# A change to a kernel

A Trainium2 kernel in raw Bass. Each change is traced through the code before it is run; then its result is given, and at the end why.

## The inputs

From the reference program:

~~~python
D_MODEL = 1024
BATCH = 1
SEQ = 256
DEPTH = 2
BLOCK = 128
EPS = 1e-6
NEG = -1e30
MLA_HEADS = 8
MLA_Q_RANK = 256
MLA_KV_RANK = 128
MLA_NOPE = 64
MLA_ROPE = 32
MLA_V = 64
MLA_WIDTH = MLA_HEADS * MLA_V
ROPE_THETA = 10000.0
SWA_HEADS = 8
SWA_KV_HEADS = 2
SWA_GROUP = SWA_HEADS // SWA_KV_HEADS
SWA_HEAD_DIM = 64
SWA_WINDOW = 128
SWA_WIDTH = SWA_HEADS * SWA_HEAD_DIM
SWA_KV_WIDTH = SWA_KV_HEADS * SWA_HEAD_DIM
DIFF_HEADS = 4
DIFF_HEAD_DIM = 64
DIFF_WIDTH = DIFF_HEADS * 2 * DIFF_HEAD_DIM
REL_BUCKETS = 32
REL_MAX_DIST = 128
REL_HEADS = SWA_HEADS + DIFF_HEADS
N_BRANCH = 3
IN_SPLITS = (MLA_Q_RANK, MLA_KV_RANK, MLA_ROPE, MLA_WIDTH,
             SWA_WIDTH, SWA_KV_WIDTH, SWA_KV_WIDTH, SWA_WIDTH,
             DIFF_WIDTH, DIFF_WIDTH, DIFF_WIDTH, DIFF_WIDTH,
             N_BRANCH * D_MODEL)
IN_COLS = sum(IN_SPLITS)
DEPTH_2 = 1
GRID_W = 64
CTX_LEN = 256
NA_HEAD_DIM = 64
N_NA_HEADS = (D_MODEL // 2) // NA_HEAD_DIM
NA_WIN_H = 8
NA_WIN_W = 16
def setup_inputs(seed=0):
    out = dict(first_inputs(seed))
    for name, value in second_inputs(seed + 1).items():
        if name != "x":
            out[name + "_2"] = value
    return out
def setup_inputs(seed=0):
    import zlib
    import numpy as np
    out = dict(_drawn_inputs(seed))
    spreads = {}
    factors = {'g_q': 2.696, 'sink': 8.0, 'g_post2_2': 4.34, 'na_rpb_2': 7.704}
    for name, (base, spread) in spreads.items():
        noise = np.random.default_rng([zlib.crc32(name.encode()), seed]).standard_normal(out[name].shape)
        drawn = base * np.exp(spread * noise) if base else spread * noise
        out[name] = jnp.asarray(drawn.astype(out[name].dtype))
    for name, factor in factors.items():
        out[name] = (out[name] * factor).astype(out[name].dtype)
    return out
~~~

## The kernel

This version passes the check below. Parts that the changes do not touch are left out, as marked.

~~~python
from contextlib import ExitStack
import math
import numpy as np
import concourse.bass as bass
from concourse import mybir
ALU = mybir.AluOpType
ACT = mybir.ActivationFunctionType
F32 = mybir.dt.float32
U32 = mybir.dt.uint32
AX_X = mybir.AxisListType.X
P = 128
D = 1024
# ... lines 13 to 18 left out
SPLIT = dict(cq=256, ckv=128, kr=32, za=512, qb=512, kb=128, vb=128, zb=512, qc=512, kc=512, vc=512, zc=512, g=3 * D)
# ... lines 20 to 32 left out
def layer_loads():
# ... lines 34 to 45 left out
    chunk("w_in", D, COL["kc"], 512)
# ... lines 47 to 64 left out
def layer_jobs():
    i = 0
    jobs = [("vc", 0, (i, i + 2)), ("vc", 1, (i, i + 2)), ("cq", 0, (i + 1, i + 3))]
    i += 4
    jobs += [("qb", 0, (i, i + 1)), ("qb", 1, (i, i + 1))]
    i += 2
    jobs += [("kb", 0, (i, i + 1)), ("vb", 0, (i, i + 1))]
    i += 2
    uq, qc, ukv, kc = (i,), (i + 1, i + 2), (i + 3,), (i + 4, i + 5)
    i += 6
    jobs += [("qr", 0, uq), ("qn", 0, uq), ("qc", 0, qc), ("qn", 1, uq), ("qc", 1, qc), ("kn", 0, ukv),
             ("kc", 0, kc), ("kn", 1, ukv), ("kc", 1, kc), ("v", 0, ukv), ("v", 1, ukv)]
    for z in range(3):
        jobs += [("z", 2 * z, (i, i + 1)), ("z", 2 * z + 1, (i, i + 1))]
        i += 4 if z < 2 else 2
    jobs += [("gate", n, ()) for n in range(2)]
    for g in range(6):
        jobs += [("g", 2 * g, (i, i + 1)), ("g", 2 * g + 1, (i, i + 1))]
        i += 2
        if g < 4:
            jobs.append(("ada", g, (i, i + 1)))
            i += 2
        if 1 <= g < 5:
            jobs.append(("modT", g - 1, ()))
    for b in range(3):
        for j in range(4):
            jobs.append(("wo", 4 * b + j, (i + j // 2,)))
        i += 2
    for t in range(2):
        jobs += [("wout", 2 * t + c, (i + 2 * c, i + 2 * c + 1)) for c in range(2)]
    i += 4
    assert i == NLOAD
    return jobs
JOBS = layer_jobs()
NJOB = len(JOBS)
BANKS = 3
FIRST_FILL = next(n for n, j in enumerate(JOBS) if j[0] == "z")
FIRST_WO = next(n for n, j in enumerate(JOBS) if j[0] == "wo")
JOB_OF = {}
for _n, _j in enumerate(JOBS):
    JOB_OF[_j[0], _j[1]] = _n
MIDDLE = JOBS[JOB_OF["qr", 0]:FIRST_FILL]
UQ_LOAD = next(i for i, load in enumerate(LOADS) if load[0] == "w_uq")
GATE_LOADS = {i: 1 + (r > 0) for i, (name, r, _, _, _) in enumerate(LOADS) if name == "mods_now"}
LAST_USER = {}
for _n, _j in enumerate(JOBS):
    for _i in _j[2]:
        LAST_USER[_i] = _n
UNITS = [("swa", h, 0) for h in range(8)] + [("diff", h, c) for h in range(4) for c in range(2)] + [("mla", h, 0) for h in range(8)]
NU = len(UNITS)
TURN = {}
for _u, _x in enumerate(UNITS):
    if not (_x[0] == "diff" and _x[2] == 0):
        TURN[_u] = len(TURN)
NTURN = len(TURN)
# ... lines 120 to 126 stand in the diff
EARLY = {0: 4, 1: 7}
KEYS_LOADS, KV_LAST = (1, 3), 3
def turn_of(l, i):
    return EARLY[i] if l == 0 and i in EARLY else MOD_LOADS + l * NLOAD + i
WHOLE = (0, 1, 2, 3)
def share(jobs, first, last, parts, t):
    pieces = []
    for j in range(first, last):
        cost = {"ada": 1 / 3, "mod": 1 / 3, "modT": 1 / 10, "modT2": 1 / 10, "gate": 1 / 10, "gate3": 1 / 10}.get(jobs[j][0])
        pieces += [(j, WHOLE, cost)] if cost else [(j, (k,), 1 / 4) for k in WHOLE]
    work = np.cumsum([p[2] for p in pieces])
    part = (np.ceil(work / work[-1] * parts - 1e-9) - 1).astype(int)
    mine = {}
    for (j, quarters, _), p in zip(pieces, part):
        if p == t:
            mine[j] = mine.get(j, ()) + quarters
    return list(mine.items())
def finished(shares):
    return [j for j, quarters in shares if 3 in quarters]
def fill_shares(t):
    return share(JOBS, FIRST_FILL, FIRST_WO, TICKS, t)
def fill_jobs(t):
    return finished(fill_shares(t))
def tile_of(u):
    kind, h, _ = UNITS[u]
    if kind == "swa":
        return h // 2, h % 2 == 1
    if kind == "diff":
        return 4 + h, True
    return 8 + h // 2, h % 2 == 1
def pv_after(tile):
    return 2 * (tile + 1) if tile < 4 else 8 + tile - 3 if tile < 8 else 12 + 2 * (tile - 7)
def turns_upto(u):
    return sum(1 for x in TURN if x <= u)
def bucket(rel):
    n = np.abs(rel)
    nf = np.maximum(n, 1).astype(np.float32)
    large = 8 + (np.log(nf / np.float32(8)) / np.float32(math.log(16.0)) * np.float32(8)).astype(np.int32)
    return np.where(rel > 0, 16, 0) + np.where(n < 8, n, np.minimum(large, 15))
def shape_constants():
    parts, later = {}, {}
    parts["ident"] = np.eye(P, dtype=np.float32)
    parts["ones"] = np.ones((P, P), np.float32)
    pos = np.arange(S, dtype=np.float32)
    inv = np.float32(10000.0) ** (-np.arange(0, ROPE, 2, dtype=np.float32) / np.float32(ROPE))
    ang = (pos[:, None] * inv[None, :]).astype(np.float32)
    cos, sin = np.cos(ang).T, np.sin(ang).T
    first = np.zeros((P, 1), np.float32)
    first[::32] = 1.0
    parts["first"] = first
    parts["fold"] = np.tile(np.eye(ROPE, dtype=np.float32), (4, 1))
    parts["eps"] = np.full((P, 1), EPS, np.float32)
    parts["half"] = np.full((P, 4), -0.5, np.float32)
    parts["cos32"] = np.concatenate([cos, cos] * 4).astype(np.float32)
# ... lines 181 to 214 left out
def na_onehot():
    qc, kc = np.arange(64)[:, None], np.arange(64)[None, :]
    dc = np.clip(kc - qc + 15, 0, 30)
    w0 = np.clip(qc - 8, 0, 48)
    out = np.zeros((32, 64, 64), np.float32)
    inside = (kc >= w0) & (kc < w0 + 16)
    out[np.where(inside, dc, 0), qc, kc] = inside
# ... lines 222 to 234 left out
    def __init__(self, sem, per=0, base=0):
        self.sem, self.per, self.base, self.l, self.n = sem, per, base, 0, 0
# ... lines 237 to 249 left out
IN2 = {k: 512 * i for i, k in enumerate(("qn", "kn", "vn", "qh", "zf", "zb", "ih", "gh"))}
ORDER2 = ("kn", "vn", "qn", "qh", "zf", "zb", "gh", "ih")
# ... lines 252 to 279 left out
def second_jobs():
# ... lines 281 to 298 left out
    jobs += [("gate2", n, ()) for n in range(2)] + [("tq", n, i["qn"]) for n in range(2)]
# ... lines 300 to 356 left out
    for n, (_, kind, i) in enumerate(loads):
# ... lines 358 to 368 left out
def blocks_kernel(nc, A, out):
    scr_t5 = nc.dram_tensor("t5_rows", (12, 32, REL), F32, kind="Internal").ap()
    scr_na = nc.dram_tensor("na_rows", (120, 4096), F32, kind="Internal").ap()
    with ExitStack() as ctx:
        arena = ctx.enter_context(nc.sbuf_tensor("arena", [P, 53200], F32))
        psum = ctx.enter_context(nc.psum_tensor("banks", [P, 8, 512], F32))
# ... lines 375 to 469 left out
        TB, OB, MB = psum[:, 5, :], psum[:, 6, :], psum[:, 7, :]
        OBv = view(OB, 2, S)
        ring_full = [sem(f"ring_full{i}") for i in range(RING)]
        job_done = Signal(sem("product_done"), NJOB)
# ... lines 474 to 531 left out
        def made(l, j):
            return (l + 1) * NJOB + j + 1
# ... lines 534 to 573 left out
        def turn_over(pe, outp, n, w=512):
            for _ in range(n):
                pe.matmul(outp[:, 0:w], ident, cst[:, 0:w], start=True, stop=True)
        @block.sync
        def _(sp):
# ... lines 579 to 593 left out
            first_mods(MODS_B[0], 1, 0)
            sp.wait_ge(job_done.sem, made(0, FIRST_MODS.index(("ada", 0)) - PRE))
            first_mods(MODS_B[1], 1, 1)
            load(0, 1)
            sp.wait_ge(job_done.sem, made(0, FIRST_MODS.index(("ada", 2)) - PRE))
            first_mods(MODS_B[2], 3, 0)
            first_mods(MODS_B[3], 3, 1)
            for l in range(LAYERS):
                for i in range(2 if l == 0 else 0, NLOAD):
                    if l == 0 and i < 8:
                        if turn_of(0, i) - RING in MODS_B:
                            sp.wait_ge(sum_read.sem, sum_read.at(0, MODS_B.index(turn_of(0, i) - RING) + 1))
                        else:
                            sp.wait_ge(part_done.sem, part_done.at(0, 1 if turn_of(0, i) - RING == EARLY[0] else 2))
                    elif i - RING in GATE_LOADS:
                        half_read = gate_read if GATE_LOADS[i - RING] == 1 else gate_sum
                        sp.wait_ge(half_read.sem, half_read.at(l, 2))
                    elif i - RING in KEYS_LOADS:
                        sp.wait_ge(ckv_done.sem, ckv_done.at(l, 1))
                    elif i >= RING:
                        sp.wait_ge(job_done.sem, made(l, LAST_USER[i - RING]))
                    else:
                        sp.wait_ge(job_done.sem, made(l - 1, LAST_USER[i - RING + NLOAD]))
                    load(l, i)
        @block.tensor
        def _(pe):
            pe.wait_ge(const_in, 32)
            pe.wait_ge(pro_c.sem, pro_c.at(0, 3))
            def bias_tables(half):
                for g in range(4):
                    r = slice(32 * g, 32 * g + 32)
                    pe.matmul((*SB, TB, OB)[g][0:120, :], TAB[r, 12:132], NAH[r, 512 * half:512 * half + 512],
                              start=True, stop=True).then_inc(pro_pe.sem, pro_pe.up())
            def turned(l, t, hf):
                pe.wait_ge(xn_ready.sem, xn_ready.at(l, t + 1))
                for i in range(4):
                    c = S * t + P * (i % 2)
                    mm = pe.transpose(XT[2 * hf + i // 2][:, c:c + P], xnv[:, t, (4 * hf + i) * P:(4 * hf + i) * P + P], ident)
                mm.then_inc(x_turned.sem, x_turned.up())
            def x_columns(l, k):
                pe.wait_ge(x_cols_a.sem, x_cols_a.at(l, k))
                pe.wait_ge(x_cols_v.sem, x_cols_v.at(l, k))
            for j, (kind, c) in enumerate(FIRST_MODS, -PRE):
                b = bank_of(0, j)
                pe.wait_ge(reader(0, j), free(0, j))
                if kind == "ada":
                    for h in range(2):
                        i = MODS_A[c + h]
                        pe.wait_ge(ring_full[i % RING], 16)
                        for k in range(4):
                            mm = pe.matmul(b[32 * k:32 * k + 32, :], cav[:, 4 * h + k, :], ring[:, i % RING, 512 * k:512 * k + 512],
                                           start=h == 0, stop=h == 1)
                else:
                    rows_job = FIRST_MODS.index(("ada", c)) - PRE
                    pe.wait_ge(reader(0, rows_job), taken(0, rows_job))
# ... lines 649 to 657 stand in the diff
                def slot(i):
                    if i not in waited:
                        waited.add(i)
                        pe.wait_ge(ring_full[turn_of(l, i) % RING], 16 * (turn_of(l, i) // RING + 1))
                    _, _, k, _, w = LOADS[i]
                    return view(ring[:, turn_of(l, i) % RING, 0:k * w], k, w)
                def pair(b, i0, c0, rhs, quarters=WHOLE):
                    for q_ in quarters:
                        i = q_ // 2
                        for kt in range(4 * (q_ % 2), 4 * (q_ % 2) + 4):
                            w = slot(i0 + kt // 4)[:, kt % 4, c0 + i * P:c0 + i * P + P]
                            mm = pe.matmul(b[:, i * S:i * S + S], w, rhs[:, kt, :], start=kt == 0, stop=kt == 7)
                    return mm
                def one(outp, i0, cols, rhs):
                    for kt in range(8):
                        mm = pe.matmul(outp, cols(slot(i0 + kt // 4)[:, kt % 4, :]), rhs[:, kt, :], start=kt == 0, stop=kt == 7)
                    return mm
                def job(j, quarters=WHOLE):
                    kind, n, loads = JOBS[j]
                    b = bank_of(l, j)
                    if 0 in quarters:
                        pe.wait_ge(reader(l, j), free(l, j))
                    if kind == "ada":
                        for h in range(2):
                            for k in range(4):
                                mm = pe.matmul(b[32 * k:32 * k + 32, :], cav[:, 4 * h + k, :], slot(loads[h])[:, k, :],
                                               start=h == 0, stop=h == 1)
                    elif kind == "modT":
                        pe.wait_ge(reader(l, JOB_OF["ada", n]), taken(l, JOB_OF["ada", n]))
                        for i in range(4):
                            c = 512 * (n % 2) + i * P
                            mm = pe.transpose(b[:, i * P:i * P + P], mrow[:, c:c + P], ident)
                    elif kind == "gate":
                        pe.wait_ge(gate_sum.sem, gate_sum.at(l, n + 1))
                        mm = pe.matmul(b, C("ones"), gate_acc[:, 512 * n:512 * n + 512], start=True, stop=True)
                    elif kind in ("qb", "qc", "kc"):
                        mm = pair(b, loads[0], n * 256, hTv)
                    elif kind == "kb":
                        mm = one(b[:, 0:S], loads[0], lambda w: w[:, 0:P], hTv)
                    elif kind == "vb":
                        for t in range(2):
                            for kt in range(8):
                                mm = pe.matmul(b[:, t * P:t * P + P], hTv[:, kt, t * P:t * P + P],
                                               slot(loads[0] + kt // 4)[:, kt % 4, P:2 * P], start=kt == 0, stop=kt == 7)
                    elif kind in ("qr", "qn"):
                        if kind == "qr":
                            pe.wait_ge(misc_read.sem, misc_read.at(l, 1))
                            pe.wait_ge(uq_ready.sem, uq_ready.at(l, 1))
                        w = view(uq_rope if kind == "qr" else uq_nope, 2, 256 if kind == "qr" else 512)
                        for i in range(2):
                            c = (2 * n + i) * P
                            for k in range(2):
                                mm = pe.matmul(b[:, i * S:i * S + S], w[:, k, c:c + P], cqv[:, k, :], start=k == 0, stop=k == 1)
                    elif kind == "kn":
                        w = slot(loads[0])
# ... lines 713 to 733 left out
                    elif kind == "wout":
                        t, c = divmod(n, 2)
                        if n == 0:
                            for i in range(4):
                                pe.wait_ge(reader(l, JOB_OF["wo", 8 + i]), taken(l, JOB_OF["wo", 8 + i]))
# ... lines 739 to 743 left out
                def diff_values(t, kts):
                    j = JOB_OF["vc", t]
# ... lines 746 to 754 left out
                def latent_queries(kts):
                    j = JOB_OF["cq", 0]
# ... lines 757 to 773 left out
                    if 7 in kts:
                        mm.then_inc(ckv_done.sem, ckv_done.up())
                    return mm
                def scores(u):
                    if u >= 2:
                        pe.wait_ge(exp_done.sem, exp_done.at(l, u))
                    for t in range(2):
                        a = slice(t * P, t * P + P)
                        for i in range(2):
                            kind, h, c = UNITS[u + i]
                            r = slice(64 * i, 64 * i + 64)
                            if kind == "swa":
                                q_, k_ = qbv[r, h // 2, a], kbv[r, (h // 4) ^ i, :]
                            elif kind == "diff":
                                q_, k_ = qcv[r, h, a], kcv[r, h, :]
                            else:
                                q_, k_ = qav[0:QK, h, a], kav[0:QK, h, :]
                            mm = pe.matmul(SB[i][:, t * S:t * S + S], q_, k_, start=True, stop=True)
                            if t == 1:
                                mm.then_inc(s_done.sem, s_done.up())
                def turn(u):
                    n = TURN[u]
                    pe.wait_ge(pn_done.sem, pn_done.at(l, u + 1))
                    pe.wait_ge(pt_done.sem, pt_done.at(l, n))
                    for kt in range(2):
                        for t in range(2):
                            mm = pe.transpose(TB[:, kt * S + t * P:kt * S + t * P + P],
                                              Ev[:, u % 3, t * S + kt * P:t * S + kt * P + P], ident)
                    mm.then_inc(t_done.sem, t_done.up())
                def values(u):
                    m, _ = tile_of(u)
                    pe.wait_ge(pt_done.sem, pt_done.at(l, TURN[u] + 1))
                    if m >= 2:
                        pe.wait_ge(o_read.sem, o_read.at(l, m - 1))
                    both = (u,) if UNITS[u][0] == "diff" else (u - 1, u)
                    for kt in range(2):
                        for x_ in both:
                            kind, h, _ = UNITS[x_]
                            n, half = TURN[x_], x_ % 2
                            rows = slice(0, P) if kind == "diff" else slice(64 * half, 64 * half + 64)
                            v_ = (vbv[:, kt, 64 * (h // 4):64 * (h // 4) + 64] if kind == "swa" else
                                  vcv[:, kt, h * P:h * P + P] if kind == "diff" else vmv[:, kt, h * 64:h * 64 + 64])
                            mm = pe.matmul(OBv[rows, m % 2, :], v_, pTv[:, n % 2, kt * S:kt * S + S], start=kt == 0, stop=kt == 1)
                            if kt == 1:
                                mm.then_inc(pv_done.sem, pv_done.up())
                if l == 0:
                    front, back = range(4), range(4, 8)
                    x_columns(0, 1)
                    diff_values(0, front)
                    x_columns(0, 2)
                    diff_values(1, front).then_inc(part_done.sem, part_done.up())
                    latent_queries(front)
                    latent_keys(front).then_inc(part_done.sem, part_done.up())
                    for n in range(2):
                        pe.wait_ge(sum_read.sem, sum_read.at(0, 2 * n + 2))
# ... lines 829 to 835 stand in the diff
                    diff_values(1, back)
                    latent_queries(back)
                    pe.wait_ge(tables_in, 160)
                    pe.matmul(MB[0:12, :], TAB[0:33, 0:12], T5[0:33, :], start=True, stop=True).then_inc(pro_pe.sem, pro_pe.up())
                    latent_keys(back)
                else:
                    x_columns(l, 2)
                    diff_values(0, range(7))
                    for hf in range(2):
                        turned(l, 1, hf)
                    diff_values(0, range(7, 8))
                    x_columns(l, 4)
                    diff_values(1, range(8))
                    latent_queries(range(8))
                    latent_keys(range(8))
                if l == 0:
                    pe.wait_ge(pro_v.sem, pro_v.at(0, 1))
                pe.wait_ge(misc_read.sem, misc_read.at(l, 0))
                job(JOB_OF["qb", 0])
                pe.wait_ge(sq_ready.sem, sq_ready.at(l, 1))
                for i in range(3):
                    mm = pe.matmul(MB[:, S * (i // 2):S * (i // 2) + S], ones, E[:, i * S:i * S + S], start=i != 1, stop=i != 0)
                mm.then_inc(misc_done.sem, misc_done.up())
                pe.wait_ge(ckv_read.sem, ckv_read.at(l, 1))
                pe.matmul(SB[0][NOPE:QK, 0:S], C("fold"), root, start=True, stop=True).then_inc(ckv_done.sem, ckv_done.up())
                if l == 0:
                    pe.wait_ge(ckv_read.sem, ckv_read.at(l, 2))
                    bias_tables(0)
                job(JOB_OF["qb", 1])
                if l == 0:
                    pe.wait_ge(pro_v.sem, pro_v.at(0, 5))
                    bias_tables(1)
                job(JOB_OF["kb", 0])
                job(JOB_OF["vb", 0])
                pe.wait_ge(kb_ready.sem, kb_ready.at(l, 1))
                for i in range(2):
                    mm = pe.matmul(bank_of(l, JOB_OF["kb", 0])[64 * i:64 * i + 64, S:2 * S], ident[:, 64 - 64 * i:P - 64 * i],
                                   kbv[:, 0, :], start=True, stop=True)
                mm.then_inc(kb_swapped.sem, kb_swapped.up())
                for j in range(JOB_OF["qr", 0], FIRST_FILL):
                    job(j)
                for j in range(FIRST_FILL - BANKS, FIRST_FILL):
                    pe.wait_ge(reader(l, j), taken(l, j))
                for t in range(TICKS):
                    if t < NU and t % 2 == 0:
                        scores(t)
                    if t - 1 in TURN:
                        turn(t - 1)
                    if t >= 11 and (t - 11) % 2 == 0 and (t - 11) // 2 < 4:
                        h = (t - 11) // 2
                        pe.wait_ge(sq_ready.sem, sq_ready.at(l, 2 + h))
                        pe.wait_ge(misc_read.sem, misc_read.at(l, 1))
                        if h >= 1:
                            pe.wait_ge(head_root.sem, head_root.at(l, h))
                        pe.matmul(MB[:, 0:S], ones, th[:, 512:512 + S], start=True, stop=True).then_inc(misc_done.sem, misc_done.up())
# ... lines 891 to 894 left out
                for j in range(FIRST_WO, NJOB):
                    if j == NJOB - 1 and l + 1 < LAYERS:
                        for hf in range(2):
                            turned(l + 1, 0, hf)
# ... lines 899 to 901 left out
        def _(act):
# ... lines 903 to 910 left out
            for j, (kind, c) in enumerate(FIRST_MODS, -PRE):
                if kind == "ada":
                    act.wait_ge(job_done.sem, made(0, j))
# ... lines 914 to 925 left out
            for l in range(LAYERS):
                enter("act", l)
                def copy_job(j, outp, inp, func=ACT.Copy, **kw):
                    act.wait_ge(job_done.sem, made(l, j))
# ... lines 930 to 932 left out
                for t in range(2):
                    j = JOB_OF["vc", t]
# ... lines 935 to 937 left out
                j = JOB_OF["cq", 0]
# ... lines 939 to 945 left out
                act.wait_ge(reader(l, JOB_OF["cq", 0]), taken(l, JOB_OF["cq", 0]))
                nc.scalar.activation(E[:, 0:2 * S], cq, ACT.Square, scale=256 ** -0.5).then_inc(a_own.sem, a_own.up())
                nc.scalar.activation(E[:, 2 * S:3 * S], ckv, ACT.Square, scale=P ** -0.5).then_inc(sq_ready.sem, sq_ready.up())
                for n in range(2):
                    j = JOB_OF["qb", n]
                    copy_job(j, qbT[:, 512 * n:512 * n + 512], bank_of(l, j))
                    if n == 0:
# ... lines 953 to 955 left out
                        nc.scalar.activation(qrope, MB, ACT.Ln, bias=C("eps")).then_inc(a_own.sem, a_own.up())
# ... lines 957 to 966 left out
                j = JOB_OF["vb", 0]
                copy_job(j, vb, bank_of(l, j)[:, 0:2 * P])
                for kind, n, _ in MIDDLE:
                    j = JOB_OF[kind, n]
# ... lines 971 to 975 left out
                    elif kind in ("qn", "kn"):
                        heads = (qav if kind == "qn" else kav)[0:NOPE, 4 * n:4 * n + 4, :]
                        act.wait_ge(job_done.sem, made(l, j))
# ... lines 979 to 996 left out
                for t in range(TICKS):
# ... lines 998 to 1007 left out
                    for j in fill_jobs(t):
                        kind, n, _ = JOBS[j]
                        if kind in ("modT", "gate"):
                            continue
                        act.wait_ge(job_done.sem, made(l, j))
# ... lines 1013 to 1016 left out
                        elif kind == "ada":
# ... lines 1018 to 1028 left out
                    if t >= 11 and (t - 11) % 2 == 0 and (t - 11) // 2 < 4:
# ... lines 1030 to 1033 left out
                        nc.scalar.activation(root, MB[:, 0:S], ACT.Ln, bias=C("eps")).then_inc(a_own.sem, a_own.up())
                        act.wait_ge(a_own.sem, a_own.last())
                        nc.scalar.activation(root, root, ACT.Exp, scale=-0.5).then_inc(head_root.sem, head_root.up())
                act.wait_ge(pv_done.sem, pv_done.at(l, NTURN))
                if l < LAYERS - 1:
                    act.dma_start(lv, A["lvecs"][l + 1]).then_inc(lv_in, 16)
                else:
                    act.wait_ge(job_done.sem, made(l, JOB_OF["modT", 3]))
                    act.dma_start(cxv, A["ctx_2"][0].rearrange("(t p) d -> p t d", p=P)).then_inc(cx_in, 16)
                    act.dma_start(cst2, A["consts2"]).then_inc(cst2_in, 16)
                    act.dma_start(row2_b, A["b_mod_2"][:, 2 * D:3 * D].to_broadcast([P, D])).then_inc(row_in, 16)
                    act.dma_start(row2_g, A["g_post1_2"].to_broadcast([P, D])).then_inc(row_in, 16)
                    act.wait_ge(cx_in, 16)
                    for t in range(2):
                        nc.scalar.activation(cxs[:, D * t:D * t + D], cxv[:, t, :], ACT.Square, accum_out=css[:, t:t + 1]).then_inc(cxq.sem, cxq.up())
                for t in range(2):
                    for c in range(2):
                        n = 2 * t + c
                        j = JOB_OF["wout", n]
                        act.wait_ge(job_done.sem, made(l, j))
                        nc.scalar.activation(E[:, 512 * n:512 * n + 512] if n < 3 else th[:, 0:512], bank_of(l, j), ACT.Square,
                                             scale=0.5, accum_out=s4[:, n:n + 1]).then_inc(ysq.sem, ysq.up())
                        if n == 2 and l + 1 < LAYERS:
                            act.wait_ge(ab_ready.sem, ab_ready.at(l + 1, 1))
                            for hf in range(2):
                                x_column(l + 1, 0, hf, hf + 1)
                    act.wait_ge(xup.sem, xup.at(l, t + 1))
                    nc.scalar.activation(xnv[:, t, :], xv[:, t, :], ACT.Square, accum_out=xss[:, t:t + 1]).then_inc(xsq.sem, xsq.up())
                if l + 1 < LAYERS:
                    for hf in range(2):
                        x_column(l + 1, 1, hf, hf + 3)
                leave("act")
        @block.gpsimd
        def _(pool):
            minus_half = C("half")
            def x_root(b, t):
                pool.wait_ge(xmq.sem, xmq.at(b, t + 1))
                nc.gpsimd.tensor_tensor(xrs[:, t:t + 1], xms[:, t:t + 1], minus_half[:, 0:1], ALU.pow).then_inc(xrt.sem, xrt.up())
            pool.wait_ge(const_in, 32)
            for t in range(2):
                x_root(0, t)
            pool.wait_ge(sum_read.sem, sum_read.at(0, 4))
            pool.dma_start(TAB[0:33, 0:12], A["t5_tab"]).then_inc(tables_in, 16)
            pool.dma_start(T5[0:33, :], A["t5_hot"]).then_inc(tables_in, 16)
            for g in range(4):
                pool.dma_start(TAB[32 * g:32 * g + 32, 12:132], A["na_tab"]).then_inc(tables_in, 16)
                pool.dma_start(NAH[32 * g:32 * g + 32, :], A["na_hot"][:, 1024 * g:1024 * g + 1024]).then_inc(tables_in, 16)
            pool.wait_ge(pro_v.sem, pro_v.at(0, 1))
            pool.dma_start(scr_t5, T5S[0:12, :].unsqueeze(1).to_broadcast([12, 32, REL])).then_inc(t5_out, 16)
            for l in range(LAYERS):
                enter("pool", l)
                pool.wait_ge(misc_done.sem, misc_done.at(l, 1))
                at_ = turn_of(l, UQ_LOAD)
                pool.wait_ge(ring_full[at_ % RING], 16 * (at_ // RING + 1))
                uq = ring[:, at_ % RING, 0:1536].rearrange("p (k h c) -> p k h c", k=2, h=MLA_H)
                nc.gpsimd.tensor_copy(uq_rope.rearrange("p (k h c) -> p k h c", k=2, h=MLA_H), uq[:, :, :, NOPE:])
                nc.gpsimd.tensor_copy(uq_nope.rearrange("p (k h c) -> p k h c", k=2, h=MLA_H),
# ... lines 1091 to 1097 stand in the diff
                if l == LAYERS - 1:
                    pool.wait_ge(cxm.sem, cxm.at(0, 1))
                    nc.gpsimd.tensor_tensor(crs, cms, minus_half[:, 0:2], ALU.pow).then_inc(cxr.sem, cxr.up())
                for t in range(2):
                    pool.wait_ge(yms.sem, yms.at(l, t + 1))
                    nc.gpsimd.tensor_tensor(rs[:, t:t + 1], ms[:, t:t + 1], minus_half[:, 0:1], ALU.pow).then_inc(yrs.sem, yrs.up())
                    x_root(l + 1, t)
                leave("pool")
        @block.vector
        def _(dve):
            nc.vector.memset(cact, 0.0).then_inc(zeroed.sem, zeroed.up())
            dve.wait_ge(zeroed.sem, zeroed.last())
            dve.wait_ge(pro_a.sem, pro_a.at(0, 1))
            nc.vector.tensor_scalar(silc, silc, 1.0, None, ALU.add).then_inc(zeroed.sem, zeroed.up())
            dve.wait_ge(zeroed.sem, zeroed.last())
            nc.vector.reciprocal(silc, silc).then_inc(zeroed.sem, zeroed.up())
            dve.wait_ge(zeroed.sem, zeroed.last())
            nc.vector.tensor_tensor(cav[:, :, 0], silc[:, 0:8], V("c"), ALU.mult).then_inc(pro_c.sem, pro_c.up())
            nc.vector.tensor_tensor(cav[:, :, 1], silc[:, 8:16], V("c2"), ALU.mult).then_inc(pro_c.sem, pro_c.up())
            nc.vector.tensor_tensor(cav[:, :, 2], silc[:, 16:24], V("cc2"), ALU.mult).then_inc(pro_c.sem, pro_c.up())
            def gated(l, t, c, j):
                a = slice(512 * c, 512 * c + 512)
                nc.vector.tensor_tensor(xnv[:, t, a], bank_of(l, j), G1[:, a], ALU.mult).then_inc(reader(l, j), 1)
            def x_mean(b, t):
                dve.wait_ge(xsq.sem, xsq.at(b, t + 1))
                nc.vector.tensor_scalar(xms[:, t:t + 1], xss[:, t:t + 1], 1.0 / D, EPS, ALU.mult, ALU.add).then_inc(xmq.sem, xmq.up())
            def x_scale(b, t):
                dve.wait_ge(xrt.sem, xrt.at(b, t + 1))
                nc.vector.tensor_scalar(xnv[:, t, :], xv[:, t, :], xrs[:, t:t + 1], None, ALU.mult).then_inc(xn_ready.sem, xn_ready.up())
            for t in range(2):
                x_mean(0, t)
            for t in range(2):
                x_scale(0, t)
            def x_column(l, t, hf, k):
                dve.wait_ge(x_turned.sem, x_turned.at(l, k))
                for i in range(2):
                    kt, c = 4 * hf + 2 + i, S * t + P * i
                    ins = nc.vector.tensor_scalar(hTv[:, kt, t * P:t * P + P], XT[2 * hf + 1][:, c:c + P],
                                                  AB[:, 8 + kt:9 + kt], AB[:, kt:kt + 1], ALU.mult, ALU.add)
                ins.then_inc(x_cols_v.sem, x_cols_v.up())
            def first_half(hf, cols):
                halves = lambda a: view(a, 2, 8)[:, :, 4 * hf:4 * hf + 4]
                nc.vector.tensor_tensor(halves(AB[:, 0:16]), cols, halves(lv[:, LV["bsh"][0]:LV["bsc"][1]]), ALU.add).then_inc(ab_own.sem, ab_own.up())
                dve.wait_ge(ab_own.sem, ab_own.last())
                a = slice(8 + 4 * hf, 12 + 4 * hf)
                ins = nc.vector.scalar_tensor_tensor(AB[:, a], AB[:, a], 1.0, L("gpre", 4 * hf, 4), ALU.add, ALU.mult)
                ins.then_inc(ab_first.sem, ab_first.up())
                dve.wait_ge(ab_first.sem, ab_first.last())
                for t in range(2):
                    x_column(0, t, hf, 2 * hf + 2)
            for j, (kind, c) in enumerate(FIRST_MODS, -PRE):
                if kind == "modT":
                    dve.wait_ge(job_done.sem, made(0, j))
                    nc.vector.tensor_reduce(mcv[:, 4 * c:4 * c + 4, :], partial_rows(bank_of(0, j)), AX_X,
                                            ALU.add).then_inc(reader(0, j), 1)
            dve.wait_ge(lv_in, 16)
            for c in (0, 2):
                j = FIRST_MODS.index(("modT", c)) - PRE
# ... lines 1156 to 1172 left out
            for l in range(LAYERS):
                enter("dve", l)
                dve.wait_ge(lv_in, 16 * l + 16)
                if l == 0:
                    dve.wait_ge(pro_pe.sem, pro_pe.at(0, 1))
                    nc.vector.tensor_copy(T5S[0:12, :], MB[0:12, :]).then_inc(pro_v.sem, pro_v.up())
# ... lines 1179 to 1193 left out
                def columns(n):
                    j = JOB_OF["modT", n]
                    dve.wait_ge(job_done.sem, made(l, j))
# ... lines 1197 to 1201 left out
                j = JOB_OF["kb", 0]
                dve.wait_ge(job_done.sem, made(l, j))
# ... lines 1204 to 1218 left out
                for kind, n, _ in MIDDLE:
                    if kind not in ("kc", "qr"):
                        continue
                    j = JOB_OF[kind, n]
                    dve.wait_ge(job_done.sem, made(l, j))
                    if kind == "kc":
# ... lines 1225 to 1293 left out
                for t in range(TICKS):
# ... lines 1295 to 1304 left out
                    for j in fill_jobs(t):
                        kind, n, _ = JOBS[j]
                        if kind == "modT":
                            columns(n)
                        if kind == "gate":
                            a = slice(512 * n, 512 * n + 512)
                            dve.wait_ge(job_done.sem, made(l, j))
# ... lines 1312 to 1319 left out
                    if t - 1 in TURN:
                        m, full = tile_of(t - 1)
                        if full:
                            dve.wait_ge(reader(l, JOB_OF["z", m // 2]), taken(l, JOB_OF["z", m // 2]))
# ... lines 1324 to 1333 left out
                for n in range(12):
                    j = JOB_OF["wo", n]
                    br, i2 = divmod(n, 4)
                    dve.wait_ge(job_done.sem, made(l, j))
                    if n == 0:
                        for i in range(12):
                            dve.wait_ge(reader(l, JOB_OF["g", i]), taken(l, JOB_OF["g", i]))
# ... lines 1341 to 1344 left out
                    else:
                        nc.vector.scalar_tensor_tensor(th[:, 0:512], gsl, 1.0, bank_of(l, j), ALU.add, ALU.mult).then_inc(v_own.sem, v_own.up())
                        dve.wait_ge(v_own.sem, v_own.last())
                        dve.wait_ge(reader(l, JOB_OF["wo", n - 4]), taken(l, JOB_OF["wo", n - 4]))
                        nc.vector.tensor_tensor(hT[:, a], hT[:, a], th[:, 0:512], ALU.add).then_inc(reader(l, j), 1)
                        dve.wait_ge(reader(l, j), taken(l, j))
                for c in range(4):
                    dve.wait_ge(reader(l, JOB_OF["modT", c]), taken(l, JOB_OF["modT", c]))
# ... lines 1353 to 1368 left out
                for t in range(2):
                    js = [JOB_OF["wout", 2 * t + c] for c in range(2)]
# ... lines 1371 to 1493 left out
        def _(sp):
            for i, (name, r, k, c0, w) in enumerate(LOADS2):
                if i < RING:
                    sp.wait_ge(job_done.sem, made(L2 - 1, LAST_USER[i - RING + NLOAD]))
# ... lines 1498 to 1505 left out
                else:
                    sp.wait_ge(job_done.sem, made(L2, LAST2[FREED2[i]]))
# ... lines 1508 to 1512 left out
        def _(pe):
# ... lines 1514 to 1520 left out
            def job(j, quarters=WHOLE):
                kind, n, loads = JOBS2[j]
                b = bank2(j)
                if kind in ("cT", "tkc", "tk") and 0 in quarters:
                    turn_over(pe, SB[0], {("cT", 1): 1, ("cT", 3): 2, ("tkc", 0): 2, ("tk", 0): 1}.get((kind, n), 0))
# ... lines 1526 to 1606 left out
            turn_over(pe, SB[0], 4)
# ... lines 1608 to 1672 left out
            def first_output(c, kts):
                for kt in kts:
                    mm = pe.matmul((MB, SB[0])[c], mixv[:, kt, 0:P], slot(OUT_LOAD + 2 * c + kt // 4)[:, kt % 4, :],
# ... lines 1676 to 1734 left out
            for t in range(2):
# ... lines 1736 to 1741 left out
                if t == 0:
                    turn_over(pe, OB, 1)
                for kt in range(8):
# ... lines 1745 to 1748 left out
                    mm = pe.matmul((MB, SB[0])[t][:, 0:NE], hT3v[:, kt, t * P:t * P + P], wrs[:, kt, :], start=kt == 0, stop=kt == 7)
                mm.then_inc(routed.sem, routed.up())
        @block.scalar
        def _(act):
            def out_job(j, outp, inp, func=ACT.Copy, **kw):
                act.wait_ge(job_done.sem, made(L2, j))
                nc.scalar.activation(outp, inp, func, **kw).then_inc(reader(L2, j), 1)
            def modulated(kind, i, dst, ab):
                j = JOB2[kind, i]
                b = bank2(j)
                act.wait_ge(job_done.sem, made(L2, j))
# ... lines 1760 to 1766 left out
            for t in range(2):
                j = JOB2["xT2", 2 * t]
                act.wait_ge(job_done.sem, made(L2, j))
# ... lines 1770 to 1784 left out
            for t in range(TICKS2):
# ... lines 1786 to 1795 left out
                for j in fill2(t):
# ... lines 1797 to 1800 left out
                    elif kind in ("zf", "zb"):
                        dst = EZv[:, int(kind == "zb"), 2 * (n % 2):2 * (n % 2) + 2, S * (n // 2):S * (n // 2) + S]
                        act.wait_ge(job_done.sem, made(L2, j))
# ... lines 1804 to 1836 left out
            for h in range(HG_H + 1):
                if h >= 1:
                    j = JOB2["kvc", h - 1]
                    act.wait_ge(job_done.sem, made(L2, j))
# ... lines 1841 to 1843 left out
                if h < HG_H:
                    for d in range(2):
                        j = JOB2["kkT", 2 * h + d]
                        act.wait_ge(job_done.sem, made(L2, j))
                        if h >= 2:
                            act.wait_ge(job_done.sem, made(L2, JOB2["kv", 2 * (h - 2) + 1]))
# ... lines 1850 to 1863 left out
            def output_squares(t):
                for c in range(2):
# ... lines 1866 to 1868 left out
                    else:
                        act.wait_ge(job_done.sem, made(L2, JOB2["wo2", n]))
                    b = (MB, SB[0])[c] if t == 0 else bank2(JOB2["wo2", n])
# ... lines 1872 to 1899 left out
        def _(pool):
# ... lines 1901 to 1908 left out
            pool.wait_ge(job_done.sem, made(L2, JOB2["ih", 3]))
# ... lines 1910 to 1928 left out
        def _(dve):
# ... lines 1930 to 1934 left out
            for i in (1, 3):
                j = JOB2["cT", i]
                dve.wait_ge(job_done.sem, made(L2, j))
# ... lines 1938 to 1942 left out
            for n in range(2):
                j = JOB2["tkc", n]
                dve.wait_ge(job_done.sem, made(L2, j))
                nc.vector.tensor_copy(kc2[:, 512 * n:512 * n + 512], bank2(j)).then_inc(reader(L2, j), 1)
            for t in range(2):
                j = JOB2["xT2", 2 * t + 1]
                dve.wait_ge(job_done.sem, made(L2, j))
# ... lines 1950 to 1954 left out
            def spread_gate(kind, g_, r_, p_, parts=(0, 1)):
                for n in parts:
                    j = JOB2[kind, n]
                    a = slice(512 * n, 512 * n + 512)
                    dve.wait_ge(job_done.sem, made(L2, j))
# ... lines 1960 to 1975 left out
            for kind in ("tk", "tq"):
# ... lines 1977 to 1980 left out
                for n in range(2):
# ... lines 1982 to 1984 left out
                    half, turned = th[:, 512 * n:512 * n + 512], (kr2v if kind == "tk" else qR2v)[:, 2 * n:2 * n + 2, :]
# ... lines 1986 to 1989 left out
                    nc.vector.tensor_tensor(turned, view(raw, 2, S), two(C("cosna")), ALU.mult)
# ... lines 1991 to 1993 left out
                    nc.vector.tensor_tensor(turned, turned, tmp, ALU.add).then_inc(turned2.sem, turned2.up())
# ... lines 1995 to 2068 left out
            for k in range(4):
                j = JOB2["A", k]
                dve.wait_ge(job_done.sem, made(L2, j))
                mask = C("low" if k < 2 else "high").unsqueeze(1).to_broadcast([P, 4, P])
                nc.vector.tensor_tensor(view(AT[:, 512 * k:512 * k + 512], 4, P), view(bank2(j), 4, P), mask, ALU.mult).then_inc(reader(L2, j), 1)
            for h in range(HG_H):
                S_ = SXv[h % 2]
                for s_ in range(2):
                    js = [JOB2["kv", 2 * h + d] for d in range(2)]
                    for d in range(2):
                        if s_ == 0:
                            dve.wait_ge(kv_done.sem, kv_done.at(0, 2 * h + d + 1))
                        else:
                            dve.wait_ge(job_done.sem, made(L2, js[d]))
# ... lines 2083 to 2103 left out
                for kind, n in SCAN_MODS[h]:
                    if kind == "modT2":
                        j = JOB2[kind, n]
                        dve.wait_ge(job_done.sem, made(L2, j))
# ... lines 2108 to 2133 left out
            def output_gated(t, c):
                a = slice(512 * c, 512 * c + 512)
                dve.wait_ge(wsq.sem, wsq.at(0, 2 * t + c + 1))
                b = (MB, SB[0])[c] if t == 0 else bank2(JOB2["wo2", 2 + c])
# ... lines 2138 to 2156 left out
            def router_maximum(t):
# ... lines 2158 to 2160 left out
                nc.vector.scalar_tensor_tensor(aff[:, t, :], (MB, SB[0])[t][:, 0:NE], rsn[:, 2 + t:3 + t], bw, ALU.mult, ALU.add).then_inc(own2.sem, own2.up())
# ... lines 2162 to 2203 left out
        def _(sp):
            for n, (e, kind, i) in enumerate(MLOADS):
# ... lines 2206 to 2209 left out
                elif n == 4:
                    sp.wait_ge(job_done.sem, made(L2, JOB2["oT", 1]))
                elif n == 5:
                    sp.wait_ge(job_done.sem, made(L2, JOB2["wo2", 3]))
# ... lines 2214 to 2250 left out
        def _(pe):
            for t in range(2):
                if t == 1:
                    turn_over(pe, bank[0], 1)
                pe.wait_ge(aff_ready.sem, aff_ready.at(0, t + 1))
                pe.transpose((SB[1], TB)[t][0:NE, 0:P], aff[:, t, :], ident).then_inc(rows_ready.sem, rows_ready.up())
            turn_over(pe, bank[0], 5)
            pe.wait_ge(ranked.sem, ranked.at(0, 1))
            for t in range(2):
                mm = pe.transpose(MB[:, t * NE:t * NE + NE], PA[0:NE, t * P:t * P + P], ident[0:NE, 0:NE])
# ... lines 2261 to 2272 left out
            def spread_ranks(e):
# ... lines 2274 to 2277 left out
                pe.matmul(MB, ident[0:NE, e:e + 1].to_broadcast([NE, P]), PA[0:NE, :], start=True, stop=True).then_inc(gt_rows.sem, gt_rows.up())
# ... lines 2279 to 2294 left out
            def turn(e, pc):
# ... lines 2296 to 2300 left out
                for j in range(4 * pc, min(4 * pc + 4, 11)):
# ... lines 2302 to 2305 left out
                    mm = pe.transpose(MB[:, b:b + 64], hid[0:64, c], ident[0:64, 0:64])
                mm.then_inc(tt_done.sem, tt_done.up())
            for e in range(NE):
# ... lines 2309 to 2353 left out
                for pr in range(5):
                    if e == NE - 1 and pr >= 3:
                        turn_over(pe, bank[2], pr - 2)
# ... lines 2357 to 2381 left out
        def _(act):
            for e in range(NE):
# ... lines 2384 to 2386 left out
                for pc, (c0, w) in enumerate(PIECE):
                    act.wait_ge(tt_done.sem, tt_done.at(0, 3 * e + pc + 1))
                    if pc < 2:
                        ins = nc.scalar.copy(hTv3[:, 4 * pc:4 * pc + 4, :], view(MB, 4, P)[:, :, 0:64])
                    else:
                        nc.scalar.copy(hTv3[:, 8:10, :], view(MB, 4, P)[:, 0:2, 0:64])
                        nc.scalar.copy(hTv3[:, 10, 0:32], MB[:, 2 * P:2 * P + 32])
                        for k, outp in enumerate((hTv3[:, 10, 32:64], hTv3[:, 11, 0:32])):
                            ins = nc.scalar.activation(outp, MB[:, 2 * P + 32:2 * P + 64], ACT.Copy, scale=C("turn")[:, k:k + 1])
# ... lines 2396 to 2410 left out
        def _(dve):
# ... lines 2412 to 2430 left out
            for first, last in ((0, GROUP), (GROUP, NE)):
                n = last - first
                for t in range(2):
                    ins = nc.vector.tensor_tensor(view(OH[:, t, CAP * first:CAP * last], n, CAP),
                                                  C("order").unsqueeze(1).to_broadcast([P, n, CAP]),
                                                  MB[:, t * NE + first:t * NE + last].unsqueeze(2).to_broadcast([P, n, CAP]), ALU.is_equal)
                ins.then_inc(oh_ready.sem, oh_ready.up())
            for e in range(NE):
# ... lines 2439 to 2449 left out
                nc.vector.tensor_copy(affW, MB[:, S:2 * S]).then_inc(own3.sem, own3.up())
                dve.wait_ge(own3.sem, own3.last())
                nc.vector.scalar_tensor_tensor(GT[:, e % 2, :], MB[:, 0:S], C("slot"), affW, ALU.is_equal, ALU.mult).then_inc(gt_ready.sem, gt_ready.up())
# ... lines 2453 to 2523 left out
~~~

## The check

Each version is built for the chip and then run in the instruction-level simulator with its race detector on. The run must end, and the outputs must be finite and agree with the reference within bounds. A version can fail by a data race, a semaphore race, a deadlock, NaN or inf, wrong values, a read of memory that it has not written, or a refusal by the build. The simulator fills memory that was never written with NaN and refuses most reads of bytes that still belong to an earlier tile.

## Change 1, to the kernel above

~~~diff
--- before.py
+++ after.py
@@ -120,7 +120,7 @@
 TICKS = NU + 1
 GATE_TICKS = {1: (1, (0, 1)), 2: (1, (2, 3)), 4: (2, (0, 1)), 5: (2, (2, 3))}
 SWAP = [(p + 16) % 32 for p in range(32)]
-FIRST_MODS = [("ada", 0), ("ada", 2), ("modT", 0), ("modT", 2)]
+FIRST_MODS = [("ada", 0), ("modT", 0), ("ada", 2), ("modT", 2)]
 PRE = len(FIRST_MODS)
 MOD_LOADS = 8
 MODS_A, MODS_B = (0, 1, 2, 3), (5, 6, 8, 9)
@@ -649,9 +649,11 @@
                     for i in range(4):
                         mm = pe.transpose(b[:, i * P:i * P + P], mrow[:, 256 * c + i * P:256 * c + i * P + P], ident)
                 mm.then_inc(job_done.sem, 1)
-                if kind == "ada":
+                if (kind, c) == ("ada", 0):
                     for t in range(2):
-                        turned(0, t, c // 2)
+                        turned(0, t, 0)
+                elif c == 2:
+                    turned(0, int(kind == "modT"), 1)
             for l in range(LAYERS):
                 enter("pe", l)
                 waited = set()
@@ -829,7 +831,10 @@
                         for i in range(4):
                             mm = pe.matmul(mod_cols[:, 4 * n + i:4 * n + i + 1], th[:, 512 * n + i * P:512 * n + i * P + P],
                                            ones[:, 0:1], start=True, stop=True)
+                        if n == 0:
+                            turn_over(pe, MB, 1)
                     mm.then_inc(part_done.sem, part_done.up())
+                    turn_over(pe, MB, 1)
                     x_columns(0, 3)
                     diff_values(0, back)
                     x_columns(0, 4)
@@ -1091,7 +1096,7 @@
                                       uq[:, :, :, 0:NOPE]).then_inc(uq_ready.sem, uq_ready.up())
                 if l == 0:
                     pool.wait_ge(t5_out, 16)
-                    pool.wait_ge(job_done.sem, made(0, JOB_OF["kc", 0]))
+                    pool.wait_ge(job_done.sem, made(0, JOB_OF["qn", 1]))
                     for g in range(4):
                         skew = bass.AP(tensor=scr_t5.tensor, offset=P - 1 - 32 * g, ap=[[REL - 1, 32], [32 * REL, 12], [1, BAND]])
                         pool.dma_start(bv[32 * g:32 * g + 32], skew).then_inc(t5_in, 16)
~~~

### Trace

**Step 1. The hunks in order.**
- `FIRST_MODS` becomes ada 0, modT 0, ada 2, modT 2, so j = -4, -3, -2, -1. This touches the job banks, the `reader`/`free`/`taken` counts, `job_done`, `mrow` and the ring loads.
- The PE loop keeps both `turned(0, t, 0)` after ada 0, puts `turned(0, 0, 1)` after ada 2 and `turned(0, 1, 1)` after modT 2. This touches `XT` and `x_turned`.
- `turn_over(pe, MB, 1)` is added once in the `mod_cols` loop at n = 0 and once after that loop. Each writes all 512 columns of PSUM bank 7.
- Pool's wait before the skewed loads into `bv` moves from job `kc 0` to job `qn 1`.

**Step 2. Job numbers and `job_done`.** `made(0, j)` is NJOB + j + 1: NJOB-3, NJOB-2, NJOB-1 and NJOB for the four jobs. PE increments once per job in list order, so ada 0 is still at NJOB-3, modT 0 is at NJOB-2 and ada 2 at NJOB-1. Users look positions up: `FIRST_MODS.index(("ada", 2)) - PRE` gives -2 on sync, `rows_job` is -4 for modT 0 and -2 for modT 2, and the ACT and DVE loops enumerate the same list. No printed user has the old numbers written in. PRE stays 4.

**Step 3. Banks of the jobs.** `bank_of` is left out. With BANKS = 3 and rotation by j, modT 2 at -1 then follows ada 0 (-4) in one bank, as modT 2 did in the old order. Can it overwrite rows not yet taken? `pe.wait_ge(reader(0, j), free(0, j))` precedes its writes, and modT 0 had already waited for `taken(0, -4)`. The layer's first three jobs follow -3, -2, -1; their previous occupants are now modT 0 (read by DVE), ada 2 (read by ACT) and modT 2 (DVE). Each reader increments `reader(0, j)` by its own j, so a swap of engines between -3 and -2 is carried along. The bodies of these functions are not printed.

**Step 4. Does the new order deadlock?** PE runs ada 0, which needs ring turns 0 and 1, then `turned` waits `xn_ready` 1 and 2. DVE issues both `x_scale` calls before its modT loop, and they depend on pool's `x_root`, which depends on `xmq` and `xsq`, none of which needs a job of this loop in the printed lines. modT 0 then waits for ACT's reading of ada 0; ACT's first loop item is exactly `act.wait_ge(job_done.sem, made(0, -4))`. DVE's modT 0 needs NJOB-2, already posted. ada 2 needs ring turns 2 and 3, in `MODS_A`. Does sync delay those behind something later? Its first waits in the printed part hold `MODS_B[1]`, `load(0, 1)`, `MODS_B[2]` and `MODS_B[3]`, all of turn 6 or above. Lines 579 to 593 are left out, but those waits read as the release of slots by ada 0 and ada 2. ada 2 does not need a load held behind itself. No cycle appears.

**Step 5. `mrow`.** modT c reads `mrow[:, 256 * c + i * P:...]`: columns 0..511 for c = 0 and 512..1023 for c = 2. Can ACT store ada 2's rows while PE is still transposing for modT 0? ACT waits for ada 2's `made`, and PE's matmuls complete in program order, as the Trainium skill's TensorE page states, so modT 0's transposes are complete by then. No overwrite in flight is possible whatever columns ACT chooses.

**Step 6. `x_turned` and `XT`.** The branch `elif c == 2` takes ada 2 with `int(False)` = 0 and modT 2 with 1; modT 0 takes neither branch. The increments come as (t0,h0), (t1,h0), (t0,h1), (t1,h1), the old order. DVE's `x_column(0, t, hf, 2 * hf + 2)` waits 2 for half 0 and 4 for half 1. What is new is that half 0 may be read while PE still writes `turned(0, 1, 1)`: DVE reads `XT[1]`, PE writes `XT[2]` and `XT[3]`. The Trainium skill's PSUM page makes two engines in one bank and quadrant a collision, so the four must be separate banks. One `XT` entry receives columns S·t + P·(i%2), for two t and two i: 4 × 128 = 512 fp32, a whole bank. They are therefore four different banks. ACT's lines for `XT[2 * hf]` are not shown but wait on the same unchanged count.

**Step 7. The two turn-overs: operands.** `turn_over` multiplies `ident` by `cst[:, 0:512]`, both SBUF fp32, behind `pe.wait_ge(const_in, 32)`. The output is 512 fp32, exactly one bank, with start and stop set. `mm` still names the last `mod_cols` matmul, so at n = 0 `mm.then_inc(part_done...)` marks that matmul, and no count changes: two increments from this loop as before.

**Step 8. Does bank 7 hold anything alive there?** Candidates are `mod_cols`, an `XT` entry, and the open sums.
- The sums of `diff_values`/`latent_queries` use job banks.
- `latent_keys` stays open from front to back, and `pe.matmul(MB[0:12, :], TAB[0:33, 0:12], ...)` with `start=True` stands inside that interval. A full-width write there would destroy sums in `MB`, so the latent keys are elsewhere.
- That T5 matmul comes after `x_columns(0, 4)`, so it does not settle whether `XT[2..3]` or `mod_cols` lie in `MB`. If `mod_cols` lay there, n = 0's columns would be overwritten before their reader; their definition is among the left-out lines 375 to 531. After `x_columns(0, 2)` the half-0 `XT` banks are free, so places outside `MB` exist for the eight columns.
- With the two score banks, `TB` and `OB` for `XT`, all five fit without `MB`. Nothing printed puts a live value in it at this point.

This remains the open risk.

**Step 9. After the turn-overs.** The next writer of `MB` is the T5 matmul, on the same engine, with `start=True`, and DVE's `T5S` copy waits `pro_pe.at(0, 1)` on that. PE completes in order, so the identity product lands first. DVE reads rows 0..11 of T5's own output. Later `misc` matmuls also start afresh: i = 0 has start, i = 2 has start for the second half.

**Step 10. Pool's earlier load of `bv`.** MIDDLE begins qr 0, qn 0, qc 0, qn 1, qc 1, kn 0, kc 0; the wait is three jobs earlier. The data source is ready by `pool.wait_ge(t5_out, 16)`. What might `bv` overlie? Its definition is left out. Readers of `uq_rope`, `uq_nope` and `cqv` on PE are qr 0, qn 0 and qn 1; qn 1 is the last, so its completion frees all three. `bias_tables(1)` was issued before `kb`, so the operands `TAB` and `NAH` are also read by then. The jobs no longer covered, qc 1, kn 0 and kc 0, read the ring, `hTv` and latent keys. The old wait also implied, through bank rotation, that ACT had taken qn 1; that protects PSUM and the copy's destination, a query buffer needed later for the scores, hence no natural place for `bv`. The semaphore wait is a lower threshold on a counter that PE raises.

**Step 11. Weighing.** The reorder keeps counts, banks and loads consistent, and `qn 1` is the exact last reader of the up-projection weights. The riskiest new access is the full-bank write of `MB` beside live `mod_cols`; the printed lines close only the follow-on, by the T5 matmul's `start=True`. Should `mod_cols` lie in bank 7, the failure would be a PSUM conflict or wrong values. The forecast is a pass, with that reservation.

Verdict before the run: it passes the check (chance of passing: 69 in 100).

### Result

The version read memory that it had not written, or went out of bounds.

~~~text
RuntimeError: Attempt to read data for sbuf tensor arena (id: 6) accessed memory that's partially uninitialized
~~~

## Trying a fix

The message names `arena`, the SBUF tensor, and a read of which only part had been written; it gives neither instruction nor columns. Step 7 took `const_in` at 32 as covering `cst[:, 0:512]`, which nothing printed shows. The new SBUF reads are those of `turn_over(pe, MB, 1)`, before `x_columns(0, 3)`; the other printed calls stand in the second block or later. In printed order `ident`, `ones`, `first`, `fold`, `eps` and `half` take 128 + 128 + 1 + 32 + 1 + 4 = 294 columns, so 512 columns likely reach into tables such as `cos32`, which likely arrive under a later count. The repair must supply a moving operand already present. `ident` is one: every earlier transpose reads it whole. Four 128-column products fill the same bank; a wait for the remaining constants would stall PE on an unprinted count. Both new calls need this.

~~~diff
--- before.py
+++ after.py
@@ -833,7 +833,9 @@
                                            ones[:, 0:1], start=True, stop=True)
                         if n == 0:
-                            turn_over(pe, MB, 1)
+                            for i in range(4):
+                                pe.matmul(MB[:, i * P:i * P + P], ident, ident, start=True, stop=True)
                     mm.then_inc(part_done.sem, part_done.up())
-                    turn_over(pe, MB, 1)
+                    for i in range(4):
+                        pe.matmul(MB[:, i * P:i * P + P], ident, ident, start=True, stop=True)
                     x_columns(0, 3)
                     diff_values(0, back)
~~~

Both filler products now read only `ident`, which PE has used in all its transposes, so they touch no unwritten column. They still write 512 columns of bank 7, and `mm` and the `part_done` counts are unchanged. The first fault may have hidden another: `mod_cols` or a live `XT` entry in `MB`, or an early load over something live in `bv`. Their left-out definitions keep the forecast at a guarded pass. Chance of passing: 71 in 100.

The patched version passed the check.

The patched version differs only in the filler products, which no longer read `cst[:, 0:512]`, so the unwritten bytes lay in that operand. The run confirms that `ident` is a written operand there and that filling all 512 columns of `MB` broke nothing the check compares; it was not run on a chip. It does not show that `cos32` is among the unwritten columns or arrives later: the layout was a guess at left-out lines. The patch cures the bad read, adds no wait and gives up no part of the change. Both added calls are mended.

## Why change 1 failed

The rule comes from the check: a version can fail by a read of memory that it has not written. A wait on a load's semaphore does not by itself cover columns that the load does not fill. Before the change no printed `turn_over` stood this early, and the matmuls nearby read `ident`, `ones` and data with waits of their own.

On a chip the unwritten columns would yield a meaningless product that the printed code discards: the T5 matmul and the later sums into `MB` begin with `start=True`, the sums covering all rows and both halves. The read alone therefore looks harmless there (not run), provided nothing live sits in `MB`. The placement of `mod_cols` is not printed.

The trace in hindsight. Step 7 went wrong. It closed the operand with "both SBUF fp32, behind `pe.wait_ge(const_in, 32)`", assuming without checking that two loads had filled all 512 columns of `cst`. Step 7 also miscounted: `mm.then_inc(part_done.sem, part_done.up())` stands after the `for n in range(2):` loop, at the indentation of `x_columns(0, 3)`, so it marks only the last `mod_cols` matmul of n = 1 and gives one increment, not two. The change leaves that count as it was, so this slip has no part in the failure.

The printed code gave a warning but no proof. `parts, later = {}, {}` names two groups of constants, though what goes into `later` is left out, and every `turn_over` printed in the passing kernel stands in the later blocks, so none of them showed that `cst` is full this early. The column layout and the loads are not printed, so the forecast could at best have held this open.

Step 8 asked about the bank's destination and left `mod_cols` as the open risk. That is not what the message reports. The patched version still writes the whole bank at both points and passes, so in the simulator the overwrite did no harm that the check saw; where `mod_cols` lies remains unprinted.

To carry over. When a read is added or moved to an earlier point, check that everything it reads has been written by then; a wait on a load's semaphore does not by itself prove columns that the load does not cover. The check can refuse a read of unwritten memory even if the result is thrown away.
